# A change to a kernel

A Trainium2 kernel in Tile. Each change is traced through the code before it is run; then its result is given, and at the end why.

## The inputs

From the reference program:

~~~python
D_MODEL = 1024
BATCH = 1
SEQ = 128
DEPTH = 2
DEC_BATCH = 1
DEC_SEQ = 512
PAST_LEN = 128
N_GROUPS = 4
GROUP_W = D_MODEL // N_GROUPS
HEAD_DIM = 64
CONV_CH = GROUP_W
CONV_WIDTH = 3
SGU_W = GROUP_W
SGU_HEADS = SGU_W // HEAD_DIM
CHUNK = 128
MLA_HEADS = 4
MLA_NOPE = 64
MLA_ROPE = 32
MLA_V = GROUP_W // MLA_HEADS
MLA_Q_LORA = D_MODEL // 4
MLA_KV_LORA = D_MODEL // 8
SWA_HEADS = GROUP_W // HEAD_DIM
SWA_KV_HEADS = 2
SWA_GROUP = SWA_HEADS // SWA_KV_HEADS
SWA_WINDOW = 128
SWA_BLOCK = 128
Q_BLOCK = 128
MLP_HIDDEN = 4 * D_MODEL
GRID_W = 64
ROPE_THETA = 10000.0
EPS = 1e-6
N_MOD = 6
IN_COLS = 3 * CONV_CH + 2 * SGU_W + MLA_Q_LORA + MLA_KV_LORA + MLA_ROPE + (SWA_HEADS + 2 * SWA_KV_HEADS) * HEAD_DIM
MLA_SCALE = (MLA_NOPE + MLA_ROPE) ** -0.5
SWA_SCALE = HEAD_DIM ** -0.5
NEG_INF = -1e30
kernel_name = 'hybrid_flow_prefix_step'
~~~

The reference program's inputs, by name, type and shape:

~~~text
x_prompt: float32 [1, 128, 1024]
x_sample: float32 [1, 512, 1024]
cache_mla_ckv: float32 [1, 2, 128, 128]
cache_mla_kpe: float32 [1, 2, 128, 32]
cache_swa_k: float32 [1, 2, 128, 2, 64]
cache_swa_v: float32 [1, 2, 128, 2, 64]
c: float32 [1, 1024]
c_ctx: float32 [1024]
w_ada: float32 [2, 1024, 6144]
b_ada: float32 [2, 6144]
norm1: float32 [2, 1024]
norm2: float32 [2, 1024]
w_in: float32 [2, 1024, 2208]
conv_w: float32 [2, 3, 256]
sgu_norm: float32 [2, 256]
sgu_w: float32 [2, 4, 128, 128]
sgu_b: float32 [2, 4, 128]
mla_q_norm: float32 [2, 256]
mla_w_q_up: float32 [2, 256, 384]
mla_kv_norm: float32 [2, 128]
mla_w_kv_up: float32 [2, 128, 512]
swa_sink: float32 [2, 4]
w_out: float32 [2, 1024, 1024]
mlp_w1: float32 [2, 1024, 4096]
mlp_w2: float32 [2, 4096, 1024]
final_norm: float32 [1024]
~~~

## The kernel

This version passes the check below. Parts that the changes do not touch are left out, as marked.

~~~python
from contextlib import ExitStack
import numpy as np
import concourse.bass as bass
import concourse.tile as tile
from concourse import mybir
from concourse._compat import with_exitstack
from concourse.masks import make_identity
F32 = mybir.dt.float32
F32R = mybir.dt.float32r
BF16 = mybir.dt.bfloat16
AF = mybir.ActivationFunctionType
ALU = mybir.AluOpType
AX = mybir.AxisListType
PSUM = bass.MemoryType.PSUM
D = 1024
KT = 8
LAT = 512
CTX = 128
TOK = LAT + CTX
DEPTH = 2
HID = 4096
EPS = 1e-6
MLA_SCALE = 96 ** -0.5
SWA_SCALE = 0.125
GELU_C = 0.044715
ADA_PLAN = ((4, 4, 4), 1, (0,) * 8, (1,1,1,0,0,0,0,0))
K_FIRST = (0, 1, 2, 3, 4, 5, 6, 7)
NORM_AT = (3, 4, 5, 6)
CB_AT = 2
NB = 4
POOLED = (0, 1, 2, 3)
C1 = ((1, 1), )
C2 = ((1, 1, 0), (1, 0, 0))
SIDE = ()
ORDER2 = ("sgu", "up", "ckv", "cq", "kpe", "k", "q", "v")
GELU_S = float(np.sqrt(2.0 / np.pi))
HALVES = ((0, 384), (384, 256))
REGIONS = (((0, 384, 0),), ((384, 128, 0), (512, 128, 1)))
U_SQ, U_SK, U_AC, U_AX, U_AB = 0, 2, 3, 5, 7
U_W1 = 9
U_W2 = 41
N_UNITS = 73
V_BADA, V_N1, V_N2, V_QN, V_CW, V_SB, V_END = 0, 48, 56, 64, 66, 72, 76
R_KV, R_SG, R_SINK, R_END = 0, 128, 384, 388
@with_exitstack
def step_kernel(ctx, tc, xT, wf, wt, wt3, wo1, wo2, wq, wkvs, wada, wnat, wnat2, vec, rows, fnorm, cvec, cache, kpec,
                masks, rope_s, rope_q, rope_k, o_y, o_ckv, o_kpe, o_k, o_v):
    nc = tc.nc
    const = ctx.enter_context(tc.tile_pool(name="const", bufs=1))
    lay = ctx.enter_context(tc.tile_pool(name="lay", bufs=1))
    pool_a = ctx.enter_context(tc.tile_pool(name="pa", bufs=12))
    pool_b = ctx.enter_context(tc.tile_pool(name="pb", bufs=6))
    pool_p = ctx.enter_context(tc.tile_pool(name="pp", bufs=5))
    pool_t = ctx.enter_context(tc.tile_pool(name="pt", bufs=3))
    rawp = ctx.enter_context(tc.tile_pool(name="raw", bufs=3))
    hlp = ctx.enter_context(tc.tile_pool(name="hl", bufs=4))
    t2 = ctx.enter_context(tc.tile_pool(name="t2", bufs=3))
    sm = ctx.enter_context(tc.tile_pool(name="sm", bufs=2))
    mm = ctx.enter_context(tc.tile_pool(name="mm", bufs=2, space=PSUM))
    fl = ctx.enter_context(tc.tile_pool(name="fl", bufs=2, space=PSUM))
    s2 = ctx.enter_context(tc.tile_pool(name="s2", bufs=2, space=PSUM))
    uid = [0]
    def nm(s):
        uid[0] += 1
        return f"{s}_{uid[0]}"
    turn = [0]
    def bank(s="bk", which=None):
        if which is None:
            which = turn[0]
            turn[0] ^= 1
        return (mm, fl)[which].tile([128, 512], F32, tag=("mm", "fl")[which], name=nm(s))
    def bank2(s="bk2"):
        return s2.tile([128, 2, 512], F32, tag="s2", name=nm(s))
    def ta(shape, s, dt=F32R):
        return pool_a.tile(shape, dt, tag="a", name=nm(s))
    def tb(shape, s, dt=F32R):
        return pool_b.tile(shape, dt, tag="b", name=nm(s))
    def tp(shape, s):
        return pool_p.tile(shape, F32, tag="p", name=nm(s))
    def tt(shape, s, dt=F32R):
        return pool_t.tile(shape, dt, tag="t", name=nm(s))
    def pair():
        return [ta([128, 2, TOK], "y") for _ in range(2)]
    def tmp2(shape, s):
        return t2.tile(shape, F32, tag="t2", name=nm(s))
    def f(ap):
        return ap.bitcast(F32)
    x = const.tile([128, KT, TOK], F32, name="x")
    cb = const.tile([128, 2, D], F32, name="cb")
    cs = const.tile([128, 2, KT], F32, name="cs")
    nc.sync.dma_start(out=cs, in_=cvec)
    vecs = []
    for l in range(DEPTH):
        vecs.append(const.tile([128, V_END], F32, name=f"vec{l}"))
    nc.sync.dma_start(out=vecs[0], in_=vec[0])
    for k in range(0, KT, 2):
        nc.scalar.dma_start(out=x[:, k:k + 2, :], in_=xT[:, k:k + 2, :])
    ident = const.tile([128, 128], F32, name="ident")
    make_identity(nc, ident)
    ones = const.tile([128, 1], F32, name="ones")
    nc.vector.memset(ones, 1.0)
    mhalf = const.tile([128, 8], F32, name="mhalf")
    nc.gpsimd.memset(mhalf, -0.5)
    fn = const.tile([128, KT], F32, name="fn")
    msk = const.tile([128, 768], BF16, name="msk")
    rq = const.tile([128, TOK], F32, name="rq")
    def late_consts():
        wide = tt([128, 768], "wide", F32)
        nc.sync.dma_start(out=wide, in_=masks)
        nc.vector.tensor_copy(msk, wide)
        nc.sync.dma_start(out=vecs[1], in_=vec[1])
        nc.sync.dma_start(out=rq, in_=rope_q)
        nc.sync.dma_start(out=fn, in_=fnorm)
    ce = const.tile([128, 2, KT], F32, name="ce")
    nc.scalar.activation(ce, cs, AF.Exp, scale=-1.0)
    nc.vector.tensor_scalar_add(ce, ce, 1.0)
    nc.vector.reciprocal(ce, ce)
    nc.vector.tensor_mul(cs, cs, ce)
    def broadcast_c():
        for g in range(2):
            for j in range(2):
                ps = bank("cb")
                for i in range(4):
                    k = 4 * j + i
                    nc.tensor.matmul(ps[:, 128 * i:128 * (i + 1)], lhsT=cs[:, g, k:k + 1].to_broadcast([128, 128]),
                                     rhs=ident, start=True, stop=True)
                nc.scalar.copy(cb[:, g, 512 * j:512 * (j + 1)], ps)
    modt = [const.tile([128, 2, 48], F32, name=f"mod{l}") for l in range(DEPTH)]
    mods = [[modt[l][:, g, :] for g in range(2)] for l in range(DEPTH)]
    gains = [[[const.tile([128, KT], F32, name=f"gain{l}{g}{n}") for n in range(2)] for g in range(2)]
             for l in range(DEPTH)]
    def ada_tile(l, ct, pool=None):
        raw = pool([128, D], "adaw", F32) if pool else rawp.tile([128, D], F32, tag="raw", name=nm("adaw"))
        nc.sync.dma_start(out=raw, in_=wada[l, ct])
        junk = bank2("junk").rearrange("p a b -> p (a b)")
        for g in range(2):
            nc.vector.tensor_tensor_reduce(
                out=raw if g else junk, in0=raw, in1=cb[:, g, :], op0=ALU.mult, op1=ALU.add, scale=1.0,
                scalar=vecs[l][:, V_BADA + ct:V_BADA + ct + 1], accum_out=mods[l][g][:, ct:ct + 1])
        v, k = divmod(ct, KT)
        if v in (1, 4):
            gain(l, v // 4, k, 1)
    def gain(l, n, k, w):
        base, c0 = (V_N1, V_N2)[n], (KT, 4 * KT)[n] + k
        for g in range(2):
            nc.vector.scalar_tensor_tensor(
                out=gains[l][g][n][:, k:k + w], in0=mods[l][g][:, c0:c0 + w], scalar=1.0,
                in1=vecs[l][:, base + k:base + k + w], op0=ALU.add, op1=ALU.mult)
    class AdaRows:
        def __init__(self, k0, nk):
            self.k0, self.nk = k0, nk
            self.ps = bank2("adar") if nk == 4 else bank("adar").rearrange("p (v n) -> p v n", v=2)
        def step(self, k, raw):
            w = 128 * self.nk
            for v in range(2):
                nc.tensor.matmul(self.ps[0:2, v, :], lhsT=cs[:, :, k], rhs=raw[:, w * v:w * v + w],
                                 start=(k == 0 and (v == 0 or self.nk == 4)),
                                 stop=(k == KT - 1 and (v == 1 or self.nk == 4)))
        def finish(self):
            k0, nk = self.k0, self.nk
            r = ta([128, 2, 128 * nk], "adas", F32)
            nc.scalar.copy(r[0:2], self.ps[0:2])
            pt = bank("adat")
            for v in range(2):
                for k in range(nk):
                    c0 = 2 * (nk * v + k)
                    nc.tensor.transpose(pt[:, c0:c0 + 2], r[0:2, v, 128 * k:128 * k + 128], ident[0:2, 0:2])
            for v in range(2):
                c0 = KT * v + k0
                nc.vector.tensor_tensor(
                    out=modt[0][:, :, c0:c0 + nk].rearrange("p g k -> p k g"),
                    in0=pt[:, 2 * nk * v:2 * nk * (v + 1)].rearrange("p (k g) -> p k g", g=2),
                    in1=vecs[0][:, V_BADA + c0:V_BADA + c0 + nk].unsqueeze(2).to_broadcast([128, nk, 2]), op=ALU.add)
            gain(0, 0, k0, nk)
    def ada_stream():
        for v in range(2, 6):
            for k in range(KT):
                yield 0, v * KT + k
        for ct in range(48):
            yield 1, ct
    ada_it = ada_stream()
    ada_block = [0]
    def ada_steps(n, pool=None):
        for _ in range(n):
            t = next(ada_it, None)
            if t is not None:
                ada_tile(*t, pool)
    def load_unit(src, n=1024, pool=False):
        raw = rawp.tile([128, 1024], F32, tag="raw", name=nm("raw"))
        nc.sync.dma_start(out=raw[:, :n], in_=src)
        hl = hlp.tile([128, 2, 1024], F32R, tag="hl", name=nm("hl"))
        nc.scalar.copy(hl[:, 0, :n], raw[:, :n])
        (nc.gpsimd if pool else nc.vector).tensor_sub(hl[:, 1, :n], raw[:, :n], f(hl[:, 0, :n]))
        return hl
    def transpose(out, src):
        nc.tensor.transpose(out, src, ident)
    def mm3(out, lhs, rhs, start, stop):
        nc.tensor.matmul(out, lhsT=lhs[0], rhs=rhs[0], start=start, stop=False)
        nc.tensor.matmul(out, lhsT=lhs[0], rhs=rhs[1], start=False, stop=False)
        nc.tensor.matmul(out, lhsT=lhs[1], rhs=rhs[0], start=False, stop=stop)
    def split(h_out, l_out, src):
        nc.scalar.copy(h_out, src)
        nc.vector.tensor_sub(l_out, src, f(h_out))
    class Norm:
        def __init__(self):
            self.rb = None
            self.s = tp([128, TOK], "ss")
        def add(self, k, t0, n, pool=False):
            if k == 0:
                nc.scalar.activation(self.s[:, t0:t0 + n], x[:, k, t0:t0 + n], AF.Square)
                return
            sq = tmp2([128, 384], "sq")
            nc.scalar.activation(sq[:, :n], x[:, k, t0:t0 + n], AF.Square)
            (nc.gpsimd if pool else nc.vector).tensor_add(self.s[:, t0:t0 + n], self.s[:, t0:t0 + n], sq[:, :n])
        def rstd(self, half):
            for rb in self.rstd_steps(half):
                pass
            return rb
        def rstd_steps(self, half):
            t0, n = HALVES[half]
            nt = n // 128
            two = bank2("rb")
            rb, ps = two[:, 0, :], two[:, 1, :]
            for i in range(nt):
                nc.tensor.matmul(ps[:, i:i + 1], lhsT=self.s[:, t0 + 128 * i:t0 + 128 * (i + 1)],
                                 rhs=ones, start=True, stop=True)
            st = sm.tile([128, 2, 4], F32, tag="nst", name=nm("nst"))
            nc.vector.tensor_scalar(out=st[:, 0, :nt], in0=ps[:, :nt], scalar1=1.0 / D, scalar2=EPS,
                                    op0=ALU.mult, op1=ALU.add)
            nc.gpsimd.tensor_tensor(out=st[:, 1, :nt], in0=st[:, 0, :nt], in1=mhalf[:, :nt], op=ALU.pow)
            yield rb
            for i in range(nt):
                nc.tensor.matmul(rb[:, 128 * i:128 * (i + 1)],
                                 lhsT=st[:, 1, i:i + 1].to_broadcast([128, 128]), rhs=ident,
                                 start=True, stop=True)
            yield rb
    def first_modulate():
        h = [ta([128, 2, TOK], "h") for _ in range(KT)]
        ar = AdaRows(0, 4)
        norm = Norm()
        for k in range(KT):
            for t0, n in HALVES:
                norm.add(k, t0, n)
        nrb = tp([128, TOK], "rbs")
        ts = [None] * KT
        for i in range(3):
            two = ta([128, 2, TOK], "xr", F32)
            ts[2 * i], ts[2 * i + 1] = two[:, 0, :], two[:, 1, :]
        ts[6], ts[7] = tp([128, TOK], "xr"), tp([128, TOK], "xr")
        def norm_steps():
            for half, (t0, n) in enumerate(HALVES):
                for rb in norm.rstd_steps(half):
                    yield
                nc.scalar.copy(nrb[:, t0:t0 + n], rb[:, :n])
            for k in range(KT):
                nc.vector.tensor_mul(ts[k], x[:, k, :], nrb)
            yield
        with tc.manual_schedule(engines={mybir.EngineType.PE}):
            steps = norm_steps()
            for k in range(KT):
                raw = (tb if k % 2 == 0 or k >= 6 else tt)([128, D], "adan", F32)
                nc.sync.dma_start(out=raw, in_=wnat[k])
                ar.step(k, raw)
                if k in NORM_AT:
                    next(steps)
            next(steps)
            ar.finish()
            ar = AdaRows(4, 2)
            for k in range(0, KT, 2):
                raw = tb([128, 2, 512], "adan", F32)
                nc.sync.dma_start(out=raw, in_=wnat2[:, k:k + 2, :])
                if k == CB_AT:
                    broadcast_c()
                for i in range(2):
                    ar.step(k + i, raw[:, i, :])
            ar.finish()
        for k in (6, 7):
            ada_tile(0, k, tb)
            ada_tile(0, KT + k, tb)
        for k in K_FIRST:
            t = ts[k]
            for t0, n, g in ((0, LAT, 0), (LAT, CTX, 1)):
                nc.scalar.activation(t[:, t0:t0 + n], t[:, t0:t0 + n], AF.Identity,
                                     scale=gains[0][g][0][:, k:k + 1], bias=mods[0][g][:, k:k + 1])
            nc.scalar.copy(h[k][:, 0, :], t)
            nc.vector.tensor_sub(h[k][:, 1, :], t, f(h[k][:, 0, :]))
        late_consts()
        return h
    class Modulate:
        def __init__(self, norm, l, which):
            self.norm, self.l, self.which, self.sh = norm, l, which, (0, 24)[which]
            self.h, self.rb = [None] * KT, [None] * 2
        def step(self, half, k):
            if half == 0:
                self.h[k] = ta([128, 2, TOK], "h")
            if k == 0:
                self.rb[half] = self.norm.rstd(half)
            b0 = HALVES[half][0]
            t = tmp2([128, 384], "mt")
            for t0, n, g in REGIONS[half]:
                o = t0 - b0
                nc.vector.scalar_tensor_tensor(
                    out=t[:, o:o + n], in0=x[:, k, t0:t0 + n], scalar=gains[self.l][g][self.which][:, k:k + 1],
                    in1=self.rb[half][:, o:o + n], op0=ALU.mult, op1=ALU.mult)
            for t0, n, g in REGIONS[half]:
                o = t0 - b0
                shift = mods[self.l][g][:, self.sh + k:self.sh + k + 1]
                hh = self.h[k][:, 0, t0:t0 + n]
                nc.scalar.activation(hh, t[:, o:o + n], AF.Identity, bias=shift)
                nc.vector.scalar_tensor_tensor(
                    out=self.h[k][:, 1, t0:t0 + n], in0=t[:, o:o + n], scalar=shift,
                    in1=f(hh), op0=ALU.add, op1=ALU.subtract)
    class Final:
        def __init__(self, norm):
            self.norm, self.rb, self.h = norm, [None] * 2, None
        def step(self, half, k):
            t0, n = HALVES[half]
            if k == 0:
                self.rb[half] = self.norm.rstd(half)
            if k % 2 == 0:
                self.y = ta([128, 2, 384], "yo", F32)
            nc.vector.scalar_tensor_tensor(out=self.y[:, k % 2, :n], in0=x[:, k, t0:t0 + n], scalar=fn[:, k:k + 1],
                                           in1=self.rb[half][:, :n], op0=ALU.mult, op1=ALU.mult)
            if k % 2:
                (nc.sync if k % 4 == 1 else nc.scalar).dma_start(out=o_y[:, k - 1:k + 1, t0:t0 + n],
                                                                 in_=self.y[:, :, :n])
    def act(h, k, t0, n):
        return h[k][:, 0, t0:t0 + n], h[k][:, 1, t0:t0 + n]
    def gate_add(ps, m, half, l, gate, norm):
        b0 = HALVES[half][0]
        for t0, n, g in REGIONS[half]:
            nc.vector.scalar_tensor_tensor(
                out=x[:, m, t0:t0 + n], in0=ps[:, t0 - b0:t0 - b0 + n],
                scalar=mods[l][g][:, gate + m:gate + m + 1], in1=x[:, m, t0:t0 + n],
                op0=ALU.mult, op1=ALU.add)
        if norm is not None:
            norm.add(m, *HALVES[half], m < 6)
    def layer(l, h, next_norm, nxt):
        vl = vecs[l]
        row = lay.tile([128, R_END], F32, tag="row", name=nm("row"))
        nc.sync.dma_start(out=row, in_=rows[l].partition_broadcast(128))
        nsink = lay.tile([128, 4], F32, tag="nsink", name=nm("nsink"))
        nc.vector.tensor_scalar_mul(nsink, row[:, R_SINK:R_SINK + 4], -1.0)
        sink = row[:, R_SINK:R_SINK + 4]
        def tm_block(srcs, kn, cols, evac):
            seq = (0, 1, 2, 3)
            us = {i: load_unit(srcs[i], kn * cols) for i in seq}
            ks = [i * kn + k for i in seq for k in range(kn)]
            if l == 0:
                ada_steps(ADA_PLAN[0][ada_block[0]], tt)
                ada_block[0] += 1
            for tiles in ((0, 1, 2), (3, 4)):
                if len(tiles) == 3:
                    pss = {t: bank("tm") for t in tiles}
                else:
                    two = bank2("tm")
                    pss = {t: two[:, i, :] for i, t in enumerate(tiles)}
                for i in seq:
                    u = us[i]
                    for t in tiles:
                        for k in range(kn):
                            kk = i * kn + k
                            mm3(pss[t][:, :cols], act(h, kk, 128 * t, 128),
                                (u[:, 0, k * cols:(k + 1) * cols], u[:, 1, k * cols:(k + 1) * cols]),
                                kk == ks[0], kk == ks[-1])
                for t in tiles:
                    evac(t, pss[t])
        st = lay.tile([128, 3, 8], F32, tag="st", name=nm("st"))
        rstd = lay.tile([128, 3, 8], F32, tag="rstd", name=nm("rstd"))
        def tm_rstd(kind, tiles, width, pre=1.0):
            a, b = tiles[0], tiles[-1] + 1
            nc.vector.tensor_scalar(out=st[:, kind, a:b], in0=st[:, kind, a:b], scalar1=pre / width,
                                    scalar2=EPS, op0=ALU.mult, op1=ALU.add)
            nc.gpsimd.tensor_tensor(out=rstd[:, kind, a:b], in0=st[:, kind, a:b], in1=mhalf[:, a:b], op=ALU.pow)
        def sumsq(kind, t, src):
            junk = tmp2([128, 256], "junk")
            nc.scalar.activation(junk[:, :src.shape[-1]], src, AF.Square, accum_out=st[:, kind, t:t + 1])
        cq = tb([128, 5, 256], "cq", F32)
        ckp = tb([128, 1280], "ckp", F32)
# ... lines 380 to 408 left out
        def gelu2(out, ps):
            a = tmp2([128, 256], "ga")
            nc.scalar.activation(a, ps, AF.Square)
            nc.vector.scalar_tensor_tensor(out=a, in0=a, scalar=1.0 / GELU_C, in1=ps, op0=ALU.add, op1=ALU.mult)
            nc.scalar.activation(a, a, AF.Tanh, scale=GELU_S * GELU_C)
            nc.vector.scalar_tensor_tensor(out=out, in0=a, scalar=1.0, in1=ps, op0=ALU.add, op1=ALU.mult)
        def evac_u(t, ps):
# ... lines 416 to 418 left out
            if t in (2, 4):
                tiles = (0, 1, 2) if t == 2 else (3, 4)
                tm_rstd(1, tiles, 128)
                for i in tiles:
                    nc.vector.scalar_tensor_tensor(
                        out=ckv[:, i, :], in0=ckv[:, i, :], scalar=rstd[:, 1, i:i + 1],
                        in1=row[:, R_KV:R_KV + 128], op0=ALU.mult, op1=ALU.mult)
            if t == 4:
                nc.sync.dma_start(out=o_ckv[l], in_=ckv[:, 4, :])
        kw = tb([128, 2, TOK], "kw")
        vw = tb([128, 5, 2, 2, 64], "vw")
        vctx = lay.tile([128, 128], F32, tag="vctx", name=nm("vctx"))
        slot_of = (0, 1, 3, 4)
        def evac_v(t, ps):
            sv = ps[:, 256:384].rearrange("p (n d) -> p n d", n=2)
            if t < 4:
                split(vw[:, slot_of[t], :, 0, :], vw[:, slot_of[t], :, 1, :], sv)
            else:
                nc.scalar.copy(vctx, ps[:, 256:384])
                nc.sync.dma_start(out=o_v[l], in_=vctx)
            gelu2(v_t[:, t, :], ps[:, :256])
            sumsq(2, t, v_t[:, t, :])
            if t in (2, 4):
                tiles = (0, 1, 2) if t == 2 else (3, 4)
                tm_rstd(2, tiles, 256, 0.25)
                a, b = tiles[0], tiles[-1] + 1
                nc.vector.tensor_scalar_mul(rstd[:, 2, a:b], rstd[:, 2, a:b], 0.5)
                for i in tiles:
                    nc.vector.scalar_tensor_tensor(
                        out=v_t[:, i, :], in0=v_t[:, i, :], scalar=rstd[:, 2, i:i + 1],
                        in1=row[:, R_SG:R_SG + 256], op0=ALU.mult, op1=ALU.mult)
                    split(vhl[0][:, i, :], vhl[1][:, i, :], v_t[:, i, :])
        tm_block([wt[l, 1, i] for i in range(4)], 2, 384, evac_v)
        tm_block([wt[l, 0, i] for i in range(4)], 2, 384, evac_u)
        tm_block([wt3[l, i] for i in range(4)], 2, 288, evac_q)
        ws = load_unit(wkvs[l, :, 512:1024], 512)
        wsH, wsL = (ws[:, s, 0:512].rearrange("p (h q) -> p h q", h=4) for s in range(2))
        for hd in range(4):
            ps = bank("sgu")
            d0 = 64 * hd
            mm3(ps[:, :320], (wsH[:, hd, :], wsL[:, hd, :]),
                (vhl[0][:, :, d0:d0 + 64], vhl[1][:, :, d0:d0 + 64]), True, True)
            nc.vector.scalar_tensor_tensor(
                out=u_t[:, :, d0:d0 + 64], in0=ps[:, :320].rearrange("p (t d) -> p t d", t=5),
                scalar=vl[:, V_SB + hd:V_SB + hd + 1], in1=u_t[:, :, d0:d0 + 64],
                op0=ALU.add, op1=ALU.mult)
        fillers = [wf[l, U_SK], wf[l, U_SQ], wf[l, U_SQ + 1]]
        fillers += [wf[l, un + c] for c in range(2) for un in (U_AC, U_AX, U_AB)] + [wo1[l, m] for m in range(8)]
        loaded = []
        def next_unit():
            while fillers and len(loaded) < 2:
                src = fillers.pop(0)
                loaded.append(load_unit(src, src.shape[-1]))
            return loaded.pop(0)
        def fm_tile():
            u = next_unit()
            out = []
            for t0, n in HALVES:
                ps = bank("fm", 1)
                for k in range(KT):
                    mm3(ps[:, :n], (u[:, 0, 128 * k:128 * (k + 1)], u[:, 1, 128 * k:128 * (k + 1)]),
                        act(h, k, t0, n), k == 0, k == KT - 1)
                out.append(ps)
                if t0 == 0:
                    yield
            if l == 0:
                ada_steps(ADA_PLAN[1])
            return out
        def run(gen):
            for _ in gen:
                pass
        rs = tt([128, 2, LAT], "rs", F32)
        nc.sync.dma_start(out=rs, in_=rope_s)
        cc = tp([128, 2, 128], "cc")
        nc.sync.dma_start(out=cc, in_=cache[l, :, 1:3, :])
        qw = [tb([128, 2, TOK], "qw") for _ in range(2)]
        xc = lay.tile([128, 3, 128], F32, tag="xc", name=nm("xc"))
        split(kw[:, 0, 256:384], kw[:, 1, 256:384], cc[:, 0, :])
        split(vw[:, 2, :, 0, :], vw[:, 2, :, 1, :], cc[:, 1, :].rearrange("p (n d) -> p n d", n=2))
        def qk(i):
            pss = yield from fm_tile()
            raw, tmp = tp([128, LAT], "fr"), tp([128, LAT], "ft")
            sc = -SWA_SCALE if i < 2 else 1.0
            nc.scalar.activation(raw[:, 0:384], pss[0][:, 0:384], AF.Copy, scale=sc)
            nc.scalar.activation(raw[:, 384:LAT], pss[1][:, 0:128], AF.Copy, scale=sc)
# ... lines 504 to 516 left out
        def sgu_fm():
            for c in range(2):
                for t0, n in HALVES:
                    ps = bank("sgut", 1)
                    for i in range(n // 128):
                        transpose(ps[:, 128 * i:128 * (i + 1)], u_t[:, t0 // 128 + i, 128 * c:128 * (c + 1)])
                    yield
                    nc.scalar.activation(y_sgu[c][:, 0, t0:t0 + n], ps[:, :n], AF.Copy, scale=0.5)
                    nc.vector.scalar_tensor_tensor(
                        out=y_sgu[c][:, 1, t0:t0 + n], in0=ps[:, :n], scalar=0.5,
                        in1=f(y_sgu[c][:, 0, t0:t0 + n]), op0=ALU.mult, op1=ALU.subtract)
        y_conv = pair()
        cbuf = [None] * 4
        def conv_c(c):
            pc = yield from fm_tile()
            t, y = tt([128, TOK], "ct", F32), tp([128, TOK], "cy")
            cbuf[2 * c], cbuf[2 * c + 1] = t, y
            for (t0, n), ps in zip(HALVES, pc):
                nc.scalar.copy(t[:, t0:t0 + n], ps[:, :n])
        def conv_x(c):
            t, y = cbuf[2 * c], cbuf[2 * c + 1]
            px = yield from fm_tile()
            for (t0, n), ps in zip(HALVES, px):
                nc.vector.tensor_mul(t[:, t0:t0 + n], t[:, t0:t0 + n], ps[:, :n])
            w = vl[:, V_CW + 3 * c:V_CW + 3 * c + 3]
            nc.scalar.activation(y, t, AF.Copy, scale=w[:, 1:2])
            for a, b in ((0, LAT), (LAT, TOK)):
                nc.vector.scalar_tensor_tensor(out=y[:, a + 1:b], in0=t[:, a:b - 1], scalar=w[:, 0:1],
                                               in1=y[:, a + 1:b], op0=ALU.mult, op1=ALU.add)
                nc.vector.scalar_tensor_tensor(out=y[:, a:b - 1], in0=t[:, a + 1:b], scalar=w[:, 2:3],
                                               in1=y[:, a:b - 1], op0=ALU.mult, op1=ALU.add)
        def conv_b(c):
            y = cbuf[2 * c + 1]
            pb = yield from fm_tile()
            for (t0, n), ps in zip(HALVES, pb):
                nc.vector.tensor_mul(y[:, t0:t0 + n], y[:, t0:t0 + n], ps[:, :n])
            split(y_conv[c][:, 0, :], y_conv[c][:, 1, :], y)
        y_swa = pair()
        RNG = ((0, 3), (0, 4), (1, 4), (2, 3))
        MSK = (384, 128, 128, 0)
        ORDER = ((0, 1, 2, 3), (2, 3, 4, 1))
        def finish(pv, dst, kt, r0, q0, n):
            yt = tmp2([128, 256], "yt")
            r = slice(r0, r0 + 64)
            nc.scalar.copy(yt[0:64, :n], pv[64:128, :n])
            nc.vector.tensor_add(yt[r, :n], pv[0:64, :n], yt[0:64, :n])
            split(dst[kt][r, 0, q0:q0 + n], dst[kt][r, 1, q0:q0 + n], yt[r, :n])
        PS, PTS = {}, {}
        def swa_front(i):
# ... lines 566 to 568 left out
            S = bank2("S")
            P = PS[i] = [tp([128, 512], "P") for _ in range(2)]
            a = sm.tile([128, 4, 2], F32, tag="as", name=nm("as"))
# ... lines 572 to 591 left out
        def swa_back(i):
            hq, hf = divmod(i, 2)
            n, g = divmod(hq, 2)
            P = PS.pop(i)
            PT = [tt([128, 2, 2, 256], "PT") for _ in range(2)]
# ... lines 597 to 619 left out
        def ctx_softmax(S, P, snk):
            a = sm.tile([128, 4, 4], F32, tag="ac", name=nm("ac"))
# ... lines 622 to 639 left out
        def ctx_transpose(P):
            ps = bank("ptc", 0)
            for i in range(4):
                transpose(ps[:, 128 * i:128 * i + 128], P[:, i, :])
            nc.scalar.copy(P.rearrange("p a b -> p (a b)"), ps)
        def swa_ctx_front():
            S2 = bank2("sc")
            S = [S2[:, i // 2, 128 * (i % 2):128 * (i % 2) + 128] for i in range(4)]
            for hq in range(4):
                n, g = divmod(hq, 2)
                r = slice(64 * n, 64 * n + 64)
                nc.tensor.matmul(S[hq], lhsT=xc[r, g, :], rhs=xc[r, 2, :], start=True, stop=True)
            P = PS["ctx"] = tt([128, 4, 128], "pc", F32)
            ctx_softmax(S, P, True)
            yield
        def swa_ctx_back():
            P = PS.pop("ctx")
            ctx_transpose(P)
            yield
            pv = bank("pvc", 0).rearrange("p (n q) -> p n q", n=4)
            for hq in range(4):
                n, g = divmod(hq, 2)
                nc.tensor.matmul(pv[64 * g:64 * g + 64, n, :], lhsT=vctx[:, 64 * n:64 * n + 64],
                                 rhs=P[:, hq, :], start=True, stop=True)
            for n in range(2):
                split(y_swa[n][:, 0, LAT:], y_swa[n][:, 1, LAT:], pv[:, n, :])
        def out_tile(m, half, parts, nrm):
            t0, n = HALVES[half]
            ps = bank("out", 1)
            for i, (k, u, c0) in enumerate(parts):
                mm3(ps[:, :n], (u[:, 0, c0:c0 + 128], u[:, 1, c0:c0 + 128]), act(ys, k, t0, n),
                    i == 0, i == len(parts) - 1)
            gate_add(ps, m, half, l, 16, nrm)
        def parts1(u):
            return [(k, u, 128 * k) for k in range(6)]
        def out1(m):
            parts = parts1(next_unit())
            out_tile(m, 0, parts, None)
            if m < NB:
                yield
                out_tile(m, 1, parts, None)
            if l == 0:
                ada_steps(ADA_PLAN[3][m])
        up = {}
        cqT = [ta([128, 2, TOK], "cqT") for _ in range(2)]
        def mla_cq():
            for c in range(2):
                for t0, n in HALVES:
                    ps = bank("cqt", 0)
                    for i in range(n // 128):
                        transpose(ps[:, 128 * i:128 * (i + 1)], cq[:, t0 // 128 + i, 128 * c:128 * (c + 1)])
                    g = vl[:, V_QN + c:V_QN + c + 1]
                    nc.scalar.activation(cqT[c][:, 0, t0:t0 + n], ps[:, :n], AF.Copy, scale=g)
                    nc.vector.scalar_tensor_tensor(
                        out=cqT[c][:, 1, t0:t0 + n], in0=ps[:, :n], scalar=g, in1=f(cqT[c][:, 0, t0:t0 + n]),
                        op0=ALU.mult, op1=ALU.subtract)
                    yield
        ckvT = ta([128, 2, TOK], "ckvT")
        ckx = lay.tile([128, 2, 128], F32R, tag="ckx", name=nm("ckx"))
        kx = lay.tile([128, 4, 128], F32, tag="kx", name=nm("kx"))
        qx = lay.tile([128, 4, 128], F32, tag="qx", name=nm("qx"))
        vm = [ta([128, 5, 2, 2, 64], "vm") for _ in range(2)]
        vmx = lay.tile([128, 256], F32, tag="vmx", name=nm("vmx"))
        kk = [tb([128, 2, TOK], "kk") for _ in range(2)]
        NOPE = (slice(0, 64), slice(64, 128))
        ROPE = (slice(64, 128), slice(0, 64))
# ... lines 706 to 748 left out
        def mla_k(pair):
            w = tuple(up["kv"][:, s, 128 * pair:128 * pair + 128] for s in range(2))
            for t0, n in HALVES:
                ps = bank("kup", 0)
                mm3(ps[:, :n], w, (ckvT[:, 0, t0:t0 + n], ckvT[:, 1, t0:t0 + n]), True, True)
                for i in range(2):
                    r = NOPE[i]
                    split(kk[i][r, 0, t0:t0 + n], kk[i][r, 1, t0:t0 + n], ps[r, :n])
                yield
            ps = bank("kx", 0)
            mm3(ps[:, 0:128], w, (ckx[:, 0, :], ckx[:, 1, :]), True, True)
            for i in range(2):
                nc.scalar.copy(kx[NOPE[i], 2 * pair + i, :], ps[NOPE[i], 0:128])
            yield
# ... lines 763 to 786 left out
        def mla_front(i):
            hd, hf = divmod(i, 2)
            ke, qq = kk[hd % 2], qqs[hd]
            P = PS[i] = [tp([128, TOK], "Pm") for _ in range(2)]
            a = sm.tile([128, 4, 2], F32, tag="as", name=nm("as"))
            for j in range(2):
                c = 2 * hf + j
                S = bank2("S")
# ... lines 795 to 804 left out
        def mla_back(i):
            hd, hf = divmod(i, 2)
            P = PS.pop(i)
            PT = [tt([128, 2, 2, 256], "PTm") for _ in range(3)]
# ... lines 809 to 828 left out
        def mla_ctx_front():
            S = bank2("sc")[:, 0, :].rearrange("p (h k) -> p h k", h=4)
            for hd in range(4):
                nc.tensor.matmul(S[:, hd, :], lhsT=qx[:, hd, :], rhs=kx[:, hd, :], start=True, stop=True)
            P = PS["ctx"] = tp([128, 4, 128], "pc")
            ctx_softmax(S, P, False)
            yield
        def mla_ctx_back():
            P = PS.pop("ctx")
            ctx_transpose(P)
            yield
            pv = bank("pvc", 0).rearrange("p (n q) -> p n q", n=4)
            for hd in range(4):
                r0 = 64 * (hd % 2)
                nc.tensor.matmul(pv[r0:r0 + 64, hd // 2, :], lhsT=vmx[:, 64 * hd:64 * hd + 64],
                                 rhs=P[:, hd, :], start=True, stop=True)
            for n in range(2):
                split(y_mla[n][:, 0, LAT:], y_mla[n][:, 1, LAT:], pv[:, n, :])
        qqs = [None] * 4
        def q_pair(pair):
            for i in range(2):
                qqs[2 * pair + i] = (tb if pair == 0 else ta)([128, 2, LAT], "qq")
            yield from mla_q(pair, qqs[2 * pair:2 * pair + 2])
        y_mla = []
# ... lines 853 to 866 left out
        def pairs(fronts, backs, fill, counts):
            run(fronts[0])
            for i, back in enumerate(backs):
                if i + 1 < len(fronts):
                    run(fronts[i + 1])
                n = counts[i % len(counts)]
                for z in range(len(n)):
                    for _ in range(n[z]):
                        next(fill, None)
                    next(back, None)
                run(back)
        def load_up():
            up["kv"] = load_unit(wkvs[l, :, 0:512], 512)
            up["q"] = load_unit(wq[l])
            yield
        later = dict(sgu=sgu_fm, up=load_up, ckv=mla_ckv, cq=mla_cq, kpe=mla_kpe, k=lambda: mla_k(0),
                     q=lambda: q_pair(0), v=mla_v)
        run(qk(2))
        run(qk(0))
# ... lines 886 to 889 left out
        for piece in ORDER2:
            if piece in later:
                run(later.pop(piece)())
        y_mla.extend(tb([128, 2, TOK], "ymla") for _ in range(2))
        ys = y_conv + y_sgu + y_swa + y_mla
        def side2():
            for m in range(8):
                yield from out1(m)
                yield
        def second():
            run(mla_k(1))
            run(q_pair(1))
            yield from mla_front(4)
# ... lines 903 to 907 left out
        mod = Modulate(norm2, l, 1)
        uo = [load_unit(wo2[l, i]) for i in range(2)]
        def parts2(m):
            return [(6 + k, uo[m // 4], 512 * k + 128 * (m % 4)) for k in range(2)]
        def out2(m, half, parts):
            out_tile(m, half, parts, norm2)
        for m in range(8):
            out2(m, 0, parts2(m))
        for m in range(NB):
            out2(m, 1, parts2(m))
        done = 0
        for m in range(NB, 8):
            out2(m, 1, parts1(load_unit(wo1[l, m], 768)) + parts2(m))
            while m > NB and done * (7 - NB) < 6 * (m - NB):
                mod.step(0, done)
                done += 1
        mod.step(0, 6)
        mod.step(0, 7)
        h2 = mod.h
        def mlp1_tile(u, ui, half):
            t0, n = HALVES[half]
            ps = bank("w1")
            for k in range(KT):
                mm3(ps[:, :n], (u[:, 0, 128 * k:128 * (k + 1)], u[:, 1, 128 * k:128 * (k + 1)]),
                    act(h2, k, t0, n), k == 0, k == KT - 1)
            r, q = tp([128, 384], "rr")[:, :n], tp([128, 384], "rq")[:, :n]
            hh = ui[:, 0, t0:t0 + n]
            nc.scalar.activation(r, ps[:, :n], AF.Relu)
            nc.gpsimd.tensor_mul(q, r, r)
            nc.scalar.activation(hh, r, AF.Square)
            nc.vector.tensor_sub(ui[:, 1, t0:t0 + n], q, f(hh))
        def mlp1(j):
            ut = [(ta if j % 2 == 0 else tb)([128, 2, TOK], "u") for _ in range(4)]
            if j == 0:
                us = [load_unit(wf[l, U_W1 + i], pool=i in POOLED) for i in range(4)]
                for half in range(2):
                    for i in range(4):
                        mlp1_tile(us[i], ut[i], half)
                        if half == 0 and i == 0:
                            for k in range(KT):
                                mod.step(1, k)
            else:
                for i in range(4):
                    u = load_unit(wf[l, U_W1 + 4 * j + i])
                    for half in range(2):
                        mlp1_tile(u, ut[i], half)
                    if l == 0:
                        ada_steps(2 if j == 1 else 1)
            return ut
        def mlp2_tile(ut, u, m, half, nrm):
            t0, n = HALVES[half]
            ps = bank("w2")
            for k in range(4):
                c0 = 256 * k + 128 * (m % 2)
                mm3(ps[:, :n], (u[:, 0, c0:c0 + 128], u[:, 1, c0:c0 + 128]), act(ut, k, t0, n), k == 0, k == 3)
            gate_add(ps, m, half, l, 40, nrm)
        def mlp2(j, ut):
            if j < 7:
                for i in range(4):
                    u = load_unit(wf[l, U_W2 + 4 * j + i])
                    for m in (2 * i, 2 * i + 1):
                        for half in range(2):
                            mlp2_tile(ut, u, m, half, None)
                    if l == 0:
                        ada_steps(1)
            else:
                us = [load_unit(wf[l, U_W2 + 4 * j + i]) for i in range(4)]
                for m in range(8):
                    mlp2_tile(ut, us[m // 2], m, 0, next_norm)
                for m in range(8):
                    mlp2_tile(ut, us[m // 2], m, 1, next_norm)
                    if m >= 2:
                        nxt.step(0, m - 2)
                for half, k in ((0, 6), (0, 7)) + tuple((1, k) for k in range(KT)):
                    nxt.step(half, k)
        prev = mlp1(0)
        for j in range(8):
            cur = prev
            if j < 7:
                prev = mlp1(j + 1)
            mlp2(j, cur)
    h = first_modulate()
    for l in range(DEPTH):
        norm = Norm()
        nxt = Modulate(norm, l + 1, 0) if l + 1 < DEPTH else Final(norm)
        layer(l, h, norm, nxt)
        h = nxt.h
def _rope(dim):
    rows = LAT // 64
    row = np.repeat(np.arange(rows, dtype=np.float32), 64)
    col = np.tile(np.arange(64, dtype=np.float32), rows)
    half = dim // 2
    inv = (np.float32(10000.0) ** (-np.arange(0, half, 2, dtype=np.float32) / np.float32(half))).astype(np.float32)
    ar, ac = row[:, None] * inv[None], col[:, None] * inv[None]
    ang = np.concatenate([ar, ar, ac, ac], axis=-1)
    sign = np.ones(dim, np.float32)
    q = dim // 4
    sign[0:q] = -1
    sign[2 * q:3 * q] = -1
    return np.cos(ang).astype(np.float32), (np.sin(ang) * sign).astype(np.float32)
def _fm(v):
    return np.swapaxes(v.reshape(v.shape[:-1] + (-1, 128)), -1, -2)
def _units(w, kts, cols):
    return w.reshape(kts, 128, cols).transpose(1, 0, 2).reshape(128, kts * cols)
def _pack(inp):
    c = np.ascontiguousarray
# ... lines 1014 to 1019 left out
    wf = np.empty((DEPTH, N_UNITS, 128, 1024), np.float32)
    wt = np.empty((DEPTH, 2, 4, 128, 768), np.float32)
    wt3 = np.empty((DEPTH, 4, 128, 576), np.float32)
    wo1 = np.empty((DEPTH, 8, 128, 768), np.float32)
    wo2 = np.empty((DEPTH, 2, 128, 1024), np.float32)
    wq = np.empty((DEPTH, 128, 1024), np.float32)
    wkvs = np.empty((DEPTH, 128, 1024), np.float32)
# ... lines 1027 to 1061 left out
        kv = inp["mla_w_kv_up"][l].reshape(128, 4, 128)
# ... lines 1063 to 1081 left out
    a["kpec"] = c(np.tile(inp["cache_mla_kpe"][0].transpose(0, 2, 1), (1, 4, 1)))
# ... lines 1083 to 1086 left out
    nxt = np.where(j <= i, 0, big).astype(np.float32)
# ... lines 1088 to 1099 left out
_ORDER = ["xT", "wf", "wt", "wt3", "wo1", "wo2", "wq", "wkvs", "wada", "wnat", "wnat2", "vec", "rows", "fnorm", "cvec", "cache", "kpec",
          "masks", "rope_s", "rope_q", "rope_k"]
_OUTS = [(128, KT, TOK), (DEPTH, 128, 128), (DEPTH, 128, 32), (DEPTH, 128, 128), (DEPTH, 128, 128)]
def kernel(**inputs):
# ... lines 1104 to 1108 left out
    for name in _ORDER:
        arr = packed[name]
        arrays[f"in_{name}"] = arr
        args.append(nc.dram_tensor(f"in_{name}", arr.shape, mybir.dt.from_np(arr.dtype), kind="ExternalInput").ap())
    for i, shape in enumerate(_OUTS):
        args.append(nc.dram_tensor(f"out_{i}", shape, F32, kind="ExternalOutput").ap())
# ... lines 1115 to 1123 left out
~~~

## The check

Each version is built for the chip and then run in the instruction-level simulator with its race detector on. The run must end, and the outputs must be finite and agree with the reference within bounds. A version can fail by a data race, a semaphore race, a deadlock, NaN or inf, wrong values, a read of memory that it has not written, or a refusal by the build. The simulator fills memory that was never written with NaN and refuses most reads of bytes that still belong to an earlier tile. Tile gives a tile its slot at its first write; tiles of one tag take their slots in the order in which the code first writes them, while other ready work may be reordered; a deadlock over slots is found when the kernel is built.

## Change 1, to the kernel above

~~~diff
--- before.py
+++ after.py
@@ -25,8 +25,8 @@
 GELU_C = 0.044715
 ADA_PLAN = ((4, 4, 4), 1, (0,) * 8, (1,1,1,0,0,0,0,0))
 K_FIRST = (0, 1, 2, 3, 4, 5, 6, 7)
-NORM_AT = (3, 4, 5, 6)
-CB_AT = 2
+NORM_AT = (2, 3)
+XR_POOL = (4, 5, 6, 7)
 NB = 4
 POOLED = (0, 1, 2, 3)
 C1 = ((1, 1), )
@@ -107,7 +107,7 @@
     def late_consts():
         wide = tt([128, 768], "wide", F32)
         nc.sync.dma_start(out=wide, in_=masks)
-        nc.vector.tensor_copy(msk, wide)
+        tc.keep_in_program_order(nc.vector.tensor_copy(msk, wide))
         nc.sync.dma_start(out=vecs[1], in_=vec[1])
         nc.sync.dma_start(out=rq, in_=rope_q)
         nc.sync.dma_start(out=fn, in_=fnorm)
@@ -129,9 +129,13 @@
     mods = [[modt[l][:, g, :] for g in range(2)] for l in range(DEPTH)]
     gains = [[[const.tile([128, KT], F32, name=f"gain{l}{g}{n}") for n in range(2)] for g in range(2)]
              for l in range(DEPTH)]
-    def ada_tile(l, ct, pool=None):
+    def ada_load(l, ct, pool=None):
         raw = pool([128, D], "adaw", F32) if pool else rawp.tile([128, D], F32, tag="raw", name=nm("adaw"))
         nc.sync.dma_start(out=raw, in_=wada[l, ct])
+        return raw
+    def ada_tile(l, ct, pool=None, raw=None):
+        if raw is None:
+            raw = ada_load(l, ct, pool)
         junk = bank2("junk").rearrange("p a b -> p (a b)")
         for g in range(2):
             nc.vector.tensor_tensor_reduce(
@@ -185,13 +189,19 @@
             t = next(ada_it, None)
             if t is not None:
                 ada_tile(*t, pool)
-    def load_unit(src, n=1024, pool=False):
-        raw = rawp.tile([128, 1024], F32, tag="raw", name=nm("raw"))
-        nc.sync.dma_start(out=raw[:, :n], in_=src)
+    def load_raw(src):
+        n = src.shape[-1]
+        raw = rawp.tile([128, 1024], F32, tag="raw", name=nm("raw"))[:, :n]
+        nc.sync.dma_start(out=raw, in_=src)
+        return raw
+    def convert(raw, pool=False):
+        n = raw.shape[-1]
         hl = hlp.tile([128, 2, 1024], F32R, tag="hl", name=nm("hl"))
-        nc.scalar.copy(hl[:, 0, :n], raw[:, :n])
-        (nc.gpsimd if pool else nc.vector).tensor_sub(hl[:, 1, :n], raw[:, :n], f(hl[:, 0, :n]))
+        nc.scalar.copy(hl[:, 0, :n], raw)
+        (nc.gpsimd if pool else nc.vector).tensor_sub(hl[:, 1, :n], raw, f(hl[:, 0, :n]))
         return hl
+    def load_unit(src, pool=False):
+        return convert(load_raw(src), pool)
     def transpose(out, src):
         nc.tensor.transpose(out, src, ident)
     def mm3(out, lhs, rhs, start, stop):
@@ -219,8 +229,7 @@
         def rstd_steps(self, half):
             t0, n = HALVES[half]
             nt = n // 128
-            two = bank2("rb")
-            rb, ps = two[:, 0, :], two[:, 1, :]
+            rb, ps = bank("rb"), bank("nss")
             for i in range(nt):
                 nc.tensor.matmul(ps[:, i:i + 1], lhsT=self.s[:, t0 + 128 * i:t0 + 128 * (i + 1)],
                                  rhs=ones, start=True, stop=True)
@@ -234,58 +243,80 @@
                                  lhsT=st[:, 1, i:i + 1].to_broadcast([128, 128]), rhs=ident,
                                  start=True, stop=True)
             yield rb
-    def first_modulate():
+    def first_modulate(srcs):
         h = [ta([128, 2, TOK], "h") for _ in range(KT)]
-        ar = AdaRows(0, 4)
         norm = Norm()
-        for k in range(KT):
-            for t0, n in HALVES:
-                norm.add(k, t0, n)
         nrb = tp([128, TOK], "rbs")
         ts = [None] * KT
         for i in range(3):
             two = ta([128, 2, TOK], "xr", F32)
             ts[2 * i], ts[2 * i + 1] = two[:, 0, :], two[:, 1, :]
         ts[6], ts[7] = tp([128, TOK], "xr"), tp([128, TOK], "xr")
-        def norm_steps():
-            for half, (t0, n) in enumerate(HALVES):
-                for rb in norm.rstd_steps(half):
-                    yield
-                nc.scalar.copy(nrb[:, t0:t0 + n], rb[:, :n])
-            for k in range(KT):
-                nc.vector.tensor_mul(ts[k], x[:, k, :], nrb)
-            yield
-        with tc.manual_schedule(engines={mybir.EngineType.PE}):
-            steps = norm_steps()
-            for k in range(KT):
-                raw = (tb if k % 2 == 0 or k >= 6 else tt)([128, D], "adan", F32)
-                nc.sync.dma_start(out=raw, in_=wnat[k])
-                ar.step(k, raw)
-                if k in NORM_AT:
-                    next(steps)
-            next(steps)
-            ar.finish()
-            ar = AdaRows(4, 2)
-            for k in range(0, KT, 2):
-                raw = tb([128, 2, 512], "adan", F32)
-                nc.sync.dma_start(out=raw, in_=wnat2[:, k:k + 2, :])
-                if k == CB_AT:
-                    broadcast_c()
-                for i in range(2):
-                    ar.step(k + i, raw[:, i, :])
-            ar.finish()
-        for k in (6, 7):
-            ada_tile(0, k, tb)
-            ada_tile(0, KT + k, tb)
-        for k in K_FIRST:
+        nat = [(tb if k % 2 == 0 or k >= 6 else tt)([128, D], "adan", F32) for k in range(KT)]
+        us = []
+        def modulate(k):
             t = ts[k]
             for t0, n, g in ((0, LAT, 0), (LAT, CTX, 1)):
                 nc.scalar.activation(t[:, t0:t0 + n], t[:, t0:t0 + n], AF.Identity,
                                      scale=gains[0][g][0][:, k:k + 1], bias=mods[0][g][:, k:k + 1])
             nc.scalar.copy(h[k][:, 0, :], t)
             nc.vector.tensor_sub(h[k][:, 1, :], t, f(h[k][:, 0, :]))
-        late_consts()
-        return h
+        def norm_steps():
+            halves = [norm.rstd_steps(half) for half in range(2)]
+            for g in halves:
+                next(g)
+            yield
+            for g, (t0, n) in zip(halves, HALVES):
+                nc.scalar.copy(nrb[:, t0:t0 + n], next(g)[:, :n])
+            for k in range(KT):
+                (nc.gpsimd if k in XR_POOL else nc.vector).tensor_mul(ts[k], x[:, k, :], nrb)
+            yield
+        engines = {mybir.EngineType.PE, mybir.EngineType.DVE, mybir.EngineType.Activation, mybir.EngineType.Pool,
+                   mybir.EngineType.SP}
+        with tc.manual_schedule(engines=engines):
+            for k in range(KT):
+                nc.sync.dma_start(out=nat[k], in_=wnat[k])
+            for k in range(KT):
+                for t0, n in HALVES:
+                    norm.add(k, t0, n)
+                if k == 3:
+                    broadcast_c()
+            ar = AdaRows(0, 4)
+            steps = norm_steps()
+            for k in range(KT):
+                ar.step(k, nat[k])
+                if k in NORM_AT:
+                    next(steps)
+            raws = [load_raw(srcs[0])]
+            ar2 = AdaRows(4, 2)
+            nat2 = []
+            for k in range(0, KT, 2):
+                nat2.append(tb([128, 2, 512], "adan", F32))
+                nc.sync.dma_start(out=nat2[-1], in_=wnat2[:, k:k + 2, :])
+            w6 = [ada_load(0, c, tb) for c in (6, KT + 6)]
+            raws.append(load_raw(srcs[1]))
+            w7 = [ada_load(0, c, tb) for c in (7, KT + 7)]
+            ar.finish()
+            modulate(0)
+            for k in range(0, KT, 2):
+                for i in range(2):
+                    ar2.step(k + i, nat2[k // 2][:, i, :])
+            us.append(convert(raws[0]))
+            for k in range(1, 4):
+                modulate(k)
+            ar2.finish()
+            us.append(convert(raws[1]))
+            modulate(4)
+            modulate(5)
+            ada_tile(0, 6, raw=w6[0])
+            ada_tile(0, KT + 6, raw=w6[1])
+            us.append(convert(load_raw(srcs[2])))
+            modulate(6)
+            ada_tile(0, 7, raw=w7[0])
+            ada_tile(0, KT + 7, raw=w7[1])
+            us.append(convert(load_raw(srcs[3])))
+            modulate(7)
+        return h, us
     class Modulate:
         def __init__(self, norm, l, which):
             self.norm, self.l, self.which, self.sh = norm, l, which, (0, 24)[which]
@@ -335,16 +366,16 @@
                 op0=ALU.mult, op1=ALU.add)
         if norm is not None:
             norm.add(m, *HALVES[half], m < 6)
-    def layer(l, h, next_norm, nxt):
+    def layer(l, h, next_norm, nxt, us):
         vl = vecs[l]
         row = lay.tile([128, R_END], F32, tag="row", name=nm("row"))
         nc.sync.dma_start(out=row, in_=rows[l].partition_broadcast(128))
         nsink = lay.tile([128, 4], F32, tag="nsink", name=nm("nsink"))
-        nc.vector.tensor_scalar_mul(nsink, row[:, R_SINK:R_SINK + 4], -1.0)
+        tc.keep_in_program_order(nc.vector.tensor_scalar_mul(nsink, row[:, R_SINK:R_SINK + 4], -1.0))
         sink = row[:, R_SINK:R_SINK + 4]
-        def tm_block(srcs, kn, cols, evac):
+        def tm_block(srcs, kn, cols, evac, us=None):
             seq = (0, 1, 2, 3)
-            us = {i: load_unit(srcs[i], kn * cols) for i in seq}
+            us = us or [load_unit(s) for s in srcs]
             ks = [i * kn + k for i in seq for k in range(kn)]
             if l == 0:
                 ada_steps(ADA_PLAN[0][ada_block[0]], tt)
@@ -448,10 +479,12 @@
                         out=v_t[:, i, :], in0=v_t[:, i, :], scalar=rstd[:, 2, i:i + 1],
                         in1=row[:, R_SG:R_SG + 256], op0=ALU.mult, op1=ALU.mult)
                     split(vhl[0][:, i, :], vhl[1][:, i, :], v_t[:, i, :])
-        tm_block([wt[l, 1, i] for i in range(4)], 2, 384, evac_v)
+        tm_block([wt[l, 1, i] for i in range(4)], 2, 384, evac_v, us)
+        if l == 0:
+            late_consts()
         tm_block([wt[l, 0, i] for i in range(4)], 2, 384, evac_u)
         tm_block([wt3[l, i] for i in range(4)], 2, 288, evac_q)
-        ws = load_unit(wkvs[l, :, 512:1024], 512)
+        ws = load_unit(wkvs[l, :, 512:1024])
         wsH, wsL = (ws[:, s, 0:512].rearrange("p (h q) -> p h q", h=4) for s in range(2))
         for hd in range(4):
             ps = bank("sgu")
@@ -468,7 +501,7 @@
         def next_unit():
             while fillers and len(loaded) < 2:
                 src = fillers.pop(0)
-                loaded.append(load_unit(src, src.shape[-1]))
+                loaded.append(load_unit(src))
             return loaded.pop(0)
         def fm_tile():
             u = next_unit()
@@ -876,7 +909,7 @@
                     next(back, None)
                 run(back)
         def load_up():
-            up["kv"] = load_unit(wkvs[l, :, 0:512], 512)
+            up["kv"] = load_unit(wkvs[l, :, 0:512])
             up["q"] = load_unit(wq[l])
             yield
         later = dict(sgu=sgu_fm, up=load_up, ckv=mla_ckv, cq=mla_cq, kpe=mla_kpe, k=lambda: mla_k(0),
@@ -917,7 +950,7 @@
             out2(m, 1, parts2(m))
         done = 0
         for m in range(NB, 8):
-            out2(m, 1, parts1(load_unit(wo1[l, m], 768)) + parts2(m))
+            out2(m, 1, parts1(load_unit(wo1[l, m])) + parts2(m))
             while m > NB and done * (7 - NB) < 6 * (m - NB):
                 mod.step(0, done)
                 done += 1
@@ -986,11 +1019,12 @@
             if j < 7:
                 prev = mlp1(j + 1)
             mlp2(j, cur)
-    h = first_modulate()
+    h, us = first_modulate([wt[0, 1, i] for i in range(4)])
     for l in range(DEPTH):
         norm = Norm()
         nxt = Modulate(norm, l + 1, 0) if l + 1 < DEPTH else Final(norm)
-        layer(l, h, norm, nxt)
+        layer(l, h, norm, nxt, us)
+        us = None
         h = nxt.h
 def _rope(dim):
     rows = LAT // 64
~~~

### Trace

1. The hunks, in order:
   - Constants: `NORM_AT` becomes `(2, 3)`, `CB_AT` goes, `XR_POOL` is new.
   - `late_consts`: the `msk` copy is wrapped in `tc.keep_in_program_order`.
   - `ada_tile` is split into `ada_load` plus compute (tags `b`, `t`, `raw`, `s2`).
   - `load_unit` becomes `load_raw` plus `convert` (tags `raw`, `hl`); the width comes from `src.shape[-1]`.
   - `rstd_steps`: `rb` and `ps` move from one `s2` pair to two `bank()` tiles (tags `mm`, `fl`).
   - `first_modulate(srcs)`: rewritten, all five engines under manual order, returns `h, us`.
   - `layer`/`tm_block` take `us`; `late_consts()` moves behind the first `tm_block`; `nsink` is wrapped.
   - Callers of `load_unit` lose the width; the main loop passes `us`, then `None`.

2. Widths. Do the shapes give the old numbers? `wt` is `(DEPTH, 2, 4, 128, 768)`, and 2·384 = 768. `wt3` ends in 576 = 2·288. `wkvs[l, :, 512:1024]` and `wkvs[l, :, 0:512]` give 512. `wo1` gives 768; `wf`, `wo2` and `wq` give 1024. `convert` writes `hl[:, s, :n]` with the same n. `tm_block` reads `u[:, 0, k*cols:(k+1)*cols]`, at most 768 or 576. All equal the old widths.

3. Generator count. `norm_steps` yields after both `next(g)` calls, and again after the muls. `NORM_AT` has k=2 and k=3, so two `next(steps)`. The first `next(g)` runs the sum matmuls, `st` and the power; the second runs the `rb` matmuls and returns `rb`, from which `nrb[:, t0:t0+n]` is copied for (0,384) and (384,256). All 640 columns of `nrb` are written before `tensor_mul(ts[k], x[:, k, :], nrb)`. Tag `nst` has two slots and two live `st` tiles. It fits.

4. PSUM turns in `first_modulate`. `turn` starts at 0. `broadcast_c`: mm, fl, mm, fl, each freed by its ScalarE copy. Half 0: rb mm, nss fl; half 1: rb mm, nss fl. So fl holds two nss tiles and mm two rb tiles, both at the limit of 2. `AdaRows(4, 2)` takes mm, first written at `ar2.step(0, ...)`, after the rb copies. `ar.finish()` takes fl for `pt`; `ar2.finish()` takes mm. mm then holds ar2 and pt2. `ar` holds one `s2` slot until its copy, and the `junk` tiles come later. Each tile's predecessor has its last read earlier in the code.

5. Accumulation. Could the start flag of another group clear bits of `ar` or `ar2`? The Trainium skill says (PSUM page) that a first matmul clears the whole bank in its quadrants. For nk=4, each v has its own bank, with start at k=0. For nk=2, one bank has start only at v=0; v=1 finds clear bits and overwrites. The rb, nss and pt tiles lie in other banks, since two live tiles do not share one. The interleaving of `ar.step` with the norm matmuls leaves the sums intact.

6. Tag `b`, six slots, under manual order on SP. First writes: nat 0,2,4,6,7 (five), then nat2 ×4, w6 ×2, w7 ×2. nat2[0] takes the sixth slot. nat2[1..3] and w6 take the slots of nat 0,2,4,6,7, read by `ar.step`, earlier in the code. w7[0] and w7[1] need nat2[0] and nat2[1], whose reads (`ar2.step(0..3)`) come later in the code than the w7 loads. Does this close a cycle?
   - SP stands at w7 until PE runs `ar2.step(0..3)`.
   - PE before that needs the transposes of `ar.finish`, which need ScalarE's copy of `r`, which needs nat 0–7: loaded before on SP.
   - ar2 needs an mm slot, freed by the rb copies, also independent of w7.
   - nat2[0] to nat2[3] are loaded before w7 on SP.
   - ScalarE's `convert(raws[0])` and `convert(raws[1])` wait on loads placed before w7.
   
   Nothing that w7 waits for sits behind w7 on SP, so with order kept per engine, as the set `engines` names it, SP only stalls. A single order across engines would be a different matter; nothing printed says so.

7. Tag `t`: nat 1,3,5 fill three slots, read by `ar.step`. Then four adaw tiles in the first `tm_block`, then `wide`. Each predecessor's reader is earlier in the code. Tag `raw`, three slots: raws[0], raws[1], srcs[2], then srcs[3] in the slot of raws[0], converted earlier. Tag `hl`, four slots: exactly the four `us`, kept until the first `tm_block` has read them; the next four are written afterwards.

8. Tag `a`, twelve slots. First writes: xr ×3, adas, h0, h1–h3, adas, h4–h7, thirteen in all. The first adas is dead after the transposes, long before h7. The xr tiles die in `modulate`. Tag `p`, five slots: ss, rbs, xr, xr; four. Tag `t2`: ScalarE squares wait for VectorE adds that come in the same order. Free of cycles.

9. Data in `modulate`. k=0..3 needs gains and shifts 0..3, written by `ar.finish()` with `gain(0, 0, 0, 4)`. k=4,5 follow `ar2.finish()`. k=6 follows `ada_tile(0, 6)` and `ada_tile(0, 14)`, whose v=1 calls `gain(0, 0, 6, 1)`; k=7 follows 7 and 15. `cb` is complete from k==3 of the norm loop. Every gain has a writer ahead of its read.

10. `XR_POOL`: GpSimd multiplies `x` by `nrb` into `ts[4..7]`. All three are SBUF fp32; `nrb` is an SBUF copy, so the ban on PSUM for that engine is not touched. The consumers on ScalarE go through tracked tiles.

11. `rstd` elsewhere: `rb` now lives in mm or fl through eight `step` calls. Can it starve others? In the out loop `bank("out", 1)` uses fl: rb at most one slot, one out tile, and nss is dead once `st` is formed. In `mlp2(7)`, rb plus one w2 tile. rb of half 0 is last read at step (0,7), before half 1's rb is first written. At most two live per tag in code order, and first writes keep that order. The `rstd` loop `for rb in ...` still ends with `rb`. In `Modulate.step` only `in1` is in PSUM, so VectorE has a single PSUM input. Two `bank()` calls keep the parity of `turn`.

12. Delayed constants. `vecs[1]` is first read by layer 1's ada tiles, after the 32 tiles of layer 0; the first `tm_block` takes only 4. `evac_v` reads `row`, `ps`, `mhalf`, not `msk` or `rq`; `qk` and the attention come later. `evac_q` and `evac_u` are partly left out, but run after `late_consts()`. `fn` is read in `Final`.

13. `keep_in_program_order` on `msk` and `nsink`: each waits on one DMA. `wide`'s slot is freed by VectorE reads earlier in the code, and layer 1's `row` by layer 0's readers, also earlier. Pinning them to code order adds no backward edge. How the builder implements the call is not shown.

14. Weighing: no certain fault was found. The riskiest access is the w7 load into slots still read by `ar2.step`; it closes because `nat2[0..3]` are loaded ahead of it on SP and PE needs nothing later from SP. The remaining doubt is the all-engine manual order, where a deadlock would be the form of failure. The forecast is a pass.

Verdict before the run: it passes the check (chance of passing: 82 in 100).

### Result

The version passed the check.

## Why change 1 passed

A near version read memory that it had not written, or went out of bounds:

~~~text
RuntimeError: Attempt to read data for sbuf tensor xr_11_142 (id: 38) accessed memory that's uninitialized
~~~

From that version to this one:

~~~diff
--- before.py
+++ after.py
@@ -26,5 +26,5 @@
 ADA_PLAN = ((4, 4, 4), 1, (0,) * 8, (1,1,1,0,0,0,0,0))
 K_FIRST = (0, 1, 2, 3, 4, 5, 6, 7)
-NORM_AT = (2, 3, 4)
+NORM_AT = (2, 3)
 XR_POOL = (4, 5, 6, 7)
 NB = 4
@@ -230,6 +230,5 @@
             t0, n = HALVES[half]
             nt = n // 128
-            two = bank2("rb")
-            rb, ps = two[:, 0, :], two[:, 1, :]
+            rb, ps = bank("rb"), bank("nss")
             for i in range(nt):
                 nc.tensor.matmul(ps[:, i:i + 1], lhsT=self.s[:, t0 + 128 * i:t0 + 128 * (i + 1)],
@@ -264,8 +263,10 @@
             nc.vector.tensor_sub(h[k][:, 1, :], t, f(h[k][:, 0, :]))
         def norm_steps():
-            for half, (t0, n) in enumerate(HALVES):
-                for rb in norm.rstd_steps(half):
-                    yield
-                nc.scalar.copy(nrb[:, t0:t0 + n], rb[:, :n])
+            halves = [norm.rstd_steps(half) for half in range(2)]
+            for g in halves:
+                next(g)
+            yield
+            for g, (t0, n) in zip(halves, HALVES):
+                nc.scalar.copy(nrb[:, t0:t0 + n], next(g)[:, :n])
             for k in range(KT):
                 (nc.gpsimd if k in XR_POOL else nc.vector).tensor_mul(ts[k], x[:, k, :], nrb)
@@ -287,5 +288,4 @@
                 if k in NORM_AT:
                     next(steps)
-            next(steps)
             raws = [load_raw(srcs[0])]
             ar2 = AdaRows(4, 2)
~~~

The easiest place to break was the count of `next(steps)` calls, since a generator stopped early drops its remaining work without complaint. Here `norm_steps` yields once after both `next(g)` calls. `NORM_AT = (2, 3)` gives two advances. The second passes that yield, copies both halves into `nrb`, and runs `tensor_mul(ts[k], x[:, k, :], nrb)` for all eight k. Those multiplies are what first write the `xr` tiles that `modulate` reads.

In the near version the generator yielded inside each `rstd_steps`, two per half, so four yields stood ahead of the multiplies and a fifth advance was needed. `NORM_AT = (2, 3, 4)` plus the closing `next(steps)` gave four. It stopped after half 1's `rb` matmuls: the second `nrb` copy and all eight multiplies were never emitted. Likely the first reader was `modulate(0)`, since counting `nm` calls makes `xr_11` the tile behind `ts[0]` and `ts[1]`; the message calls it uninitialized.

The rule comes from the code and the stated check: a version can fail by a read of memory that it has not written. The original kernel had four entries in `NORM_AT` plus `next(steps)`, five advances, which protected the same nested yields.

The other risk, `w7` loads queued before `ar2.step`, holds because `nat2[0]` to `nat2[3]` are loaded ahead of them.

The trace in hindsight. The forecast was right. Step 3 decided it: one yield, two advances, and both `nrb` ranges, (0,384) and (384,256), written before the multiplies. Step 12 calls `evac_q` partly left out, where none of its body is printed. Recounted: thirteen tag `b` tiles over six slots, with w7 taking the slots of `nat2[0]` and `nat2[1]`; thirteen first writes in tag `a`.

Step 6 rested on `manual_schedule` keeping order per engine, and step 13 on an unseen `keep_in_program_order`; the pass shows that neither produced a deadlock in this build. Step 12 touched the unprinted `evac_q` and the partly printed `evac_u`, but used only their place after `late_consts()`. The pass leaves behaviour on the chip not run.

To carry over. When work is emitted by a Python generator advanced from several places, recount its yields against all the advances after any change to either, and check that the code behind the last yield that is passed writes every tile read later.
